# Transformer block with latent attention, gated linear attention and convolutional feed-forward

A Trainium2 kernel in Tile, and a series of changes to it. Each change is traced through the code, then its result is given.

The kernel normalises and modulates 512 latent and 256 context tokens, projects them to compressed queries and keys, and runs eight attention heads in the `e1` block, then gated linear attention and a feed-forward part. Matrix operands are split into a rounded half and a remainder, and `mm3` sums three products of the halves in PSUM. For each head `softmax` writes scores into `p2` tiles from the `q2` tile of `prep_q` and the `kTh` and `kTl` tiles of `prep_k`, and `attend` transposes the probabilities and multiplies them by `VV`. Rotary terms take partitions 64 to 127: `qtab` scales the query rows, and `rot` is copied into the key rows. Tags with a fixed number of slots (`s4` 30, `whi` and `wlo` 4, `p2` 2, `pb` 4) order reuse, and the framework places every wait.

## The inputs

The reference program's inputs, by name, type and shape:

~~~text
x: float32 [1, 512, 1024]
c: float32 [1, 1024]
ctx: float32 [1, 256, 1024]
c_ctx: float32 [1024]
w_ada: float32 [1, 1024, 6144]
b_ada: float32 [1, 6144]
norm1_g: float32 [1, 1024]
w_in: float32 [1, 1024, 4800]
q_norm_g: float32 [1, 384]
w_uq: float32 [1, 384, 768]
kv_norm_g: float32 [1, 256]
w_ukv: float32 [1, 256, 1024]
gla_w_decay: float32 [1, 2, 16, 512]
gla_b_decay: float32 [1, 2, 512]
gla_norm_g: float32 [1, 128]
w_br_mla: float32 [1, 512, 1024]
w_br_gla: float32 [1, 512, 1024]
w_out: float32 [1, 1024, 1024]
norm2_g: float32 [1, 1024]
w_up: float32 [1, 1024, 5632]
conv_w: float32 [1, 3, 3, 2816]
conv_b: float32 [1, 2816]
w_down: float32 [1, 2816, 1024]
final_g: float32 [1024]
~~~

## The kernel

This version passes the check below. Parts that the changes do not touch are left out, as marked.

~~~python
from contextlib import ExitStack
import numpy as np
import concourse.bass as bass
import concourse.tile as tile
from concourse import mybir
from concourse._compat import with_exitstack
F32 = mybir.dt.float32
F32R = mybir.dt.float32r
I32 = mybir.dt.int32
AF = mybir.ActivationFunctionType
ALU = mybir.AluOpType
AX = mybir.AxisListType
T = 512
C = 256
D = 1024
KT = 8
NH = 8
GH = 4
FF = 2816
NF = FF // 128
EPS = 1e-6
ATT_SCALE = 96.0 ** -0.5
GQ_SCALE = 128.0 ** -0.5
CQ, CKV, CKR, CGQ, CGK, CGV, CGR, CLOW, CGA, CGB = (
    0, 384, 640, 672, 1184, 1696, 2208, 2720, 2752, 3776)
ROWS = [("c", 8), ("c_ctx", 8), ("norm1_g", 8), ("b_ada", 48), ("q_norm_g", 3), ("kv_norm_g", 2),
        ("gla_norm_g", 1), ("gla_b_decay", 8), ("norm2_g", 8), ("conv_b", 22)]
ROW0 = {}
_r = 0
# ... lines 30 to 32 left out
NROWS = _r
NROW1 = ROW0["q_norm_g"]
def _constants():
    k = {}
    i = np.arange(128)
    ident = np.eye(128, dtype=np.float32)
    twice_diag = np.ones((128, 128), np.float32) + ident
    below = ((i[:, None] % 64) < i[None, :64]).astype(np.float32)
    sel = np.zeros((128, 2), np.float32)
    sel[0::32, 0] = 1.0
    sel[1::32, 1] = 1.0
    t = np.arange(T)
    inv = (np.float32(10000.0) ** (-np.arange(0, 16, 2, dtype=np.float32) / np.float32(16))).astype(np.float32)
    ar = (t // 64).astype(np.float32)[:, None] * inv
    ac = (t % 64).astype(np.float32)[:, None] * inv
    cos = np.concatenate([np.cos(ar), np.cos(ar), np.cos(ac), np.cos(ac)], 1).astype(np.float32)
    sin = np.concatenate([-np.sin(ar), np.sin(ar), -np.sin(ac), np.sin(ac)], 1).astype(np.float32)
    qt = np.zeros((128, T), np.float32)
    qt[0:64] = ATT_SCALE
    qt[64:96] = cos.T * np.float32(ATT_SCALE)
    qt[96:128] = sin.T * np.float32(ATT_SCALE)
    kt = np.zeros((128, T), np.float32)
    kt[0:32] = cos.T
    kt[32:64] = sin.T
    return np.ascontiguousarray(
        np.concatenate([ident, twice_diag, below, sel, qt, kt], 1).astype(np.float32))
NCONST = 128 * 2 + 64 + 2
@with_exitstack
def block_kernel(ctx: ExitStack, tc: tile.TileContext, p, out):
    nc = tc.nc
    V, A, G, PE, SY = nc.vector, nc.scalar, nc.gpsimd, nc.tensor, nc.sync
    cnt = [0]
    def tl(pool, shape, dt, tag, bufs=None):
        cnt[0] += 1
        kw = {} if bufs is None else {"bufs": bufs}
        return pool.tile(shape, dt, name=f"{tag}_{cnt[0]}", tag=tag, **kw)
    cpool = ctx.enter_context(tc.tile_pool(name="cpool", bufs=1))
    small = ctx.enter_context(tc.tile_pool(name="small", bufs=2))
    s4 = ctx.enter_context(tc.tile_pool(name="s4", bufs=30))
    st = ctx.enter_context(tc.tile_pool(name="st", bufs=4))
    psp = ctx.enter_context(tc.tile_pool(name="psp", bufs=4, space=bass.MemoryType.PSUM))
    A.preload_act_table_set("natural_log_exp_and_others")
    def pb():
        return tl(psp, [128, 512], F32, "pb", 4)
    def p2():
        return tl(psp, [128, 1024], F32, "p2", 2)
    def S4(shape, dt=F32R):
        return tl(s4, shape, dt, "s4")
    def S4f():
        return S4([128, 1024], F32)
    def sm(n, tag, bufs=2):
        return tl(small, [128, n], F32, tag, bufs)
    def raw_tile():
        return tl(st, [128, 1024], F32, "raw", 3)
    def whl():
        return tl(st, [128, 1024], F32R, "whi", 4), tl(st, [128, 1024], F32R, "wlo", 4)
    def f(ap):
        return ap.bitcast(F32)
    def tt(eng, out_, a, b, op):
        return eng.tensor_tensor(out=out_, in0=a, in1=b, op=op)
    def sub(eng, out_, a, b):
        eng.tensor_tensor(out=out_, in0=a, in1=b, op=ALU.subtract)
    def split(hi, lo, src, eng=None):
        A.copy(hi, src)
        sub(eng or G, lo, src, f(hi))
    def mm3(o, sh, sl, mh, ml, first, last):
        PE.matmul(o, lhsT=sh, rhs=mh, start=first, stop=False)
        PE.matmul(o, lhsT=sh, rhs=ml, start=False, stop=False)
        PE.matmul(o, lhsT=sl, rhs=mh, start=False, stop=last)
    def mm(o, a, b, first=True, last=True):
        PE.matmul(o, lhsT=a, rhs=b, start=first, stop=last)
    def k3(t_, k, n):
        return t_[:, 0:k * n].rearrange("p (k n) -> p k n", k=k)
    def grp(ap, a):
        return ap.rearrange("p (a b) -> p a b", a=a)
    def rep(ap, a):
        return ap.rearrange("p (a b) -> p a b", a=1).broadcast_to([ap.shape[0], a, ap.shape[1]])
    def each(ap, n):
        return ap.rearrange("p (a b) -> p a b", b=1).broadcast_to([ap.shape[0], ap.shape[1], n])
    def rstd(ss, n, inv_n):
        v, r, t = sm(n, f"rv{n}"), sm(n, f"rr{n}"), sm(n, f"rt{n}")
        V.tensor_scalar(out=v, in0=ss, scalar1=inv_n, scalar2=EPS, op0=ALU.mult, op1=ALU.add)
        V.tensor_scalar(out=r.bitcast(I32), in0=v.bitcast(I32), scalar1=-0.5, scalar2=1597463007.0,
                        op0=ALU.mult, op1=ALU.add)
        V.tensor_scalar(out=v, in0=v, scalar1=-0.5, scalar2=None, op0=ALU.mult)
        for _ in range(3):
# ... lines 119 to 126 left out
    def rstd_exp(ss, n, inv_n):
# ... lines 128 to 131 left out
        if n == 1:
            V.tensor_scalar(out=t, in0=r, scalar1=r, scalar2=v, op0=ALU.mult, op1=ALU.mult)
            V.tensor_scalar(out=r, in0=t, scalar1=1.5, scalar2=r, op0=ALU.add, op1=ALU.mult)
        else:
            tt(V, t, r, r, ALU.mult)
            tt(V, t, t, v, ALU.mult)
            V.scalar_tensor_tensor(out=r, in0=t, scalar=1.5, in1=r, op0=ALU.add, op1=ALU.mult)
        return r
    def view(name):
        return p[name][0].rearrange("(k p) n -> p k n", p=128)
    w_in, w_ada, w_uq, w_ukv = view("w_in"), view("w_ada"), view("w_uq"), view("w_ukv")
    w_brm, w_brg, w_out, w_up, w_down = (view("w_br_mla"), view("w_br_gla"), view("w_out"), view("w_up"),
                                         view("w_down"))
    def load_cols(w, c0, n=128, k0=0, k1=KT):
        r = raw_tile()
        SY.dma_start(out=k3(r, k1 - k0, n), in_=w[:, k0:k1, c0:c0 + n])
        return r
    def split_w(r, n=1024, eng=None):
        h, l = whl()
        split(h[:, 0:n], l[:, 0:n], r[:, 0:n], eng)
        return h, l
    cst = tl(cpool, [128, NCONST], F32, "cst")
    pcol = tl(cpool, [128, 128], F32, "pcol")
    cwT = tl(cpool, [128, 198], F32, "cwT")
# ... lines 156 to 160 left out
    V.memset(ones, 1.0)
    cstat = tl(cpool, [128, KT, 32], F32, "cstat")
    modsh2 = tl(cpool, [128, 8], F32, "modsh2")
    modsc2 = tl(cpool, [128, 8], F32, "modsc2")
    b1sc = tl(cpool, [128, 8], F32, "b1sc")
    b2sc = tl(cpool, [128, 8], F32, "b2sc")
    def cols(name, j, n):
        return pcol[:, ROW0[name] + j:ROW0[name] + j + n]
    def col(name, j):
        return cols(name, j, 1)
    def mod_part(c0, acc, tile_):
        for k0 in (0, 4):
            r3 = k3(tile_(), 4, 256)
            SY.dma_start(out=r3, in_=w_ada[:, k0:k0 + 4, c0:c0 + 256])
            for k in range(4):
                c_ = cstat[:, k0 + k, 0:1]
                if k0 + k == 0:
                    V.tensor_scalar(out=acc, in0=r3[:, k, :], scalar1=c_, scalar2=None, op0=ALU.mult)
                else:
                    V.scalar_tensor_tensor(out=acc, in0=r3[:, k, :], scalar=c_, in1=acc, op0=ALU.mult, op1=ALU.add)
        return acc
    def mod_small(acc, dst, add_cols, mul_cols):
        ps = pb()
        for i in range(2):
            mm(ps[:, i:i + 1], acc[:, i * 128:(i + 1) * 128], ones[:, 0:1])
        tt(V, dst, ps[:, 0:2], add_cols, ALU.add)
        if mul_cols is not None:
            tt(V, dst, dst, mul_cols, ALU.mult)
    def mod_bcast(acc, dst):
        ps = pb()
        mm(ps[:, 0:256], ones, acc)
        tt(V, dst, dst, ps[:, 0:256], ALU.add)
    hTh = [S4([128, 2, 512]) for _ in range(4)]
    hTl = [S4([128, 2, 512]) for _ in range(4)]
    cTh, cTl = [], []
    def lat(kt, a=0, n=512):
        return hTh[kt // 2][:, kt % 2, a:a + n], hTl[kt // 2][:, kt % 2, a:a + n]
    def cxt(kt, a=0, n=256):
        return cTh[kt // 4][:, kt % 4, a:a + n], cTl[kt // 4][:, kt % 4, a:a + n]
    def tok(kt, t):
        return lat(kt, t * 128, 128) if t < 4 else cxt(kt, (t - 4) * 128, 128)
    def proj(w, ps, tokens=lat, n=512):
        wh, wl = k3(w[0], 8, 128), k3(w[1], 8, 128)
        for k in range(KT):
            h_, l_ = tokens(k)
            mm3(ps[:, 0:n], wh[:, k, :], wl[:, k, :], h_, l_, k == 0, k == 7)
    LF = S4([128, 1024])
    lfs = LF[:, 0:768]
    WD = S4([128, 1024])
    wst, smask = WD[:, 0:512], f(WD)[:, 512:1024]
    oT = [None] * 4
    with tc.tile_pool(name="e1", bufs=1) as e1:
        def EK(n=768, dt=F32):
            return tl(e1, [128, n], dt, "kT", 4)
        def EP():
            return tl(e1, [128, 768], F32, "P", 4)
        qtab = tl(e1, [128, 512], F32, "qtab")
        X0 = tl(e1, [128, 512], F32, "X", 1)
        pk, pk2, pw = X0[:, 0:128], X0[:, 128:256], grp(X0[:, 256:512], 2)
        ktab = tl(e1, [128, 512], F32, "pl", 2)
        V.memset(cstat, 0.0)
        G.memset(f(WD), 0.0)
        def load_rows(eng, name, k):
            src = p[name]
            if name == "c_ctx":
                src = src.rearrange("(a b) -> a b", b=128)
            elif name == "gla_b_decay":
                src = src[0].rearrange("x (a b) -> (x a) b", b=128)
            else:
                src = src.rearrange("x (a b) -> (x a) b", b=128)
            r0 = ROW0[name]
            eng.dma_start(out=pk[r0:r0 + k, :] if r0 < NROW1 else pk2[r0 - NROW1:r0 - NROW1 + k, :], in_=src)
        last = [None]
        def in_turn(out_, in_):
            if last[0] is None:
                last[0] = SY.dma_start(out=out_, in_=in_)
            else:
                with tc.issue_after(last[0].ins):
                    last[0] = SY.dma_start(out=out_, in_=in_)
        def load_ada(j):
            a_, b_ = S4([128, 8, 128], F32), k3(raw_tile(), 8, 128)
            in_turn(a_, w_ada[:, :, j * 128:j * 128 + 128])
            in_turn(b_, w_ada[:, :, 1024 + j * 128:1024 + j * 128 + 128])
            return a_, b_
        kvw = [[S4([128, 4, 256]) for _ in range(2)] for _ in range(2)]
        def load_w(j):
            r = EK()
            in_turn(r[:, 0:640], w_in[:, j, CQ:CQ + 640])
            split(kvw[j // 4][0][:, j % 4, :], kvw[j // 4][1][:, j % 4, :], r[:, 384:640])
            return split_w(r, 384)
        def load_x(t):
            x_t = S4([128, 1024], F32)
            src = p["x"][0, t * 128:(t + 1) * 128, :] if t < 4 else p["ctx"][0, (t - 4) * 128:(t - 3) * 128, :]
            in_turn(x_t, src)
            return x_t
        for i_, (name, k) in enumerate(ROWS):
            load_rows((A if i_ < 4 else G), name, k)
        SY.dma_start(out=cst, in_=p["consts"][:, 0:NCONST])
        xs = [load_x(t) for t in range(2)]
        junk = tl(e1, [128, 1024], mybir.dt.bfloat16, "ph", 2)
        def normalise(t0, n):
            ss = sm(n, f"ssx{n}")
            for t in range(n):
                A.activation(junk, xs[t0 + t], AF.Square, accum_out=ss[:, t:t + 1])
            r_ = rstd_exp(ss, n, 1.0 / D)
            with tc.issue_after(stat.ins):
                for t in range(n):
                    V.tensor_scalar(out=xs[t0 + t], in0=xs[t0 + t], scalar1=r_[:, t:t + 1], scalar2=None, op0=ALU.mult)
# ... lines 269 to 271 left out
        V.tensor_copy(cc, ps0[:, 0:16])
        se, sc_ = sm(16, "se", 1), sm(16, "sc_", 1)
        A.activation(se, cc, AF.Exp, scale=-1.0)
        V.tensor_scalar(out=se, in0=se, scalar1=1.0, scalar2=None, op0=ALU.add)
        V.reciprocal(sc_, se)
        tt(V, cstat[:, :, 0], cc[:, 0:8], sc_[:, 0:8], ALU.mult)
        stat = tt(V, cstat[:, :, 1], cc[:, 8:16], sc_[:, 8:16], ALU.mult)
        ps0 = pb()
        PE.transpose(ps0[:, 0:NROW1], pk[0:NROW1, :], ident[0:NROW1, 0:NROW1])
# ... lines 281 to 300 left out
        def modulated(j, ctx_, t0=0, n=None):
            n = n or (2 if ctx_ else 4)
            tp = pb()
            for t in range(n):
                PE.transpose(tp[:, t * 128:(t + 1) * 128], xs[4 * ctx_ + t0 + t][:, j * 128:(j + 1) * 128], ident)
            ht = EP()
            A.activation(ht[:, 0:128 * n], tp[:, 0:128 * n], AF.Identity, scale=scc[:, j, ctx_:ctx_ + 1],
                         bias=shc[:, j, ctx_:ctx_ + 1])
            h_, l_ = cxt(j) if ctx_ else lat(j, t0 * 128, n * 128)
            V.tensor_copy(h_, ht[:, 0:128 * n])
            sub(G if ctx_ else V, l_, ht[:, 0:128 * n], f(h_))
        def load_misc():
            r = raw_tile()
            r3 = k3(r, 8, 64)
            SY.dma_start(out=r3[:, :, 0:32], in_=w_in[:, :, CKR:CKR + 32])
            SY.dma_start(out=r3[:, :, 32:64], in_=w_in[:, :, CLOW:CLOW + 32])
            mh, ml_ = S4([128, 8, 128]), S4([128, 8, 128])
            src = k3(raw_tile(), 8, 128)
            V.tensor_copy(src[:, :, 0:32], r3[:, :, 0:32])
            sw_o = src[:, :, 32:64].rearrange("p k (a s d) -> p k a s d", a=2, s=2)
            sw_i = r3[:, :, 0:32].rearrange("p k (a s d) -> p k a s d", a=2, s=2)
            lo_o = src[:, :, 64:128].rearrange("p k (x u d) -> p k x u d", x=2, u=2)
            lo_i = r3[:, :, 32:64].rearrange("p k (x d) -> p k x d", x=2)
            for s in range(2):
                V.tensor_copy(sw_o[:, :, :, s, :], sw_i[:, :, :, 1 - s, :])
                V.tensor_copy(lo_o[:, :, :, s, :], lo_i)
            split(mh, ml_, src, V)
            return mh, ml_
        def decay_weights():
            r = raw_tile()
            for d in range(2):
                SY.dma_start(out=r[64 * d:64 * d + 16, 0:512], in_=p["gla_w_decay"][0, d])
            wd2 = S4([128, 2, 512])
            for d in range(2):
                rw = slice(64 * d, 64 * d + 16)
                split(wd2[rw, 0, :], wd2[rw, 1, :], r[rw, 0:512], V)
            for d in range(2):
                rw = slice(64 * d, 64 * d + 16)
                for n in range(3):
                    SY.dma_start(out=f(wst)[64 * d + 16 * n:64 * d + 16 * n + 16, :], in_=f(wd2)[rw, n % 2, :])
        ada = {0: load_ada(0)}
        xs += [load_x(t) for t in range(2, 4)]
# ... lines 343 to 346 left out
        normalise(2, 2)
        accK, accQ, accR = p2(), p2(), pb()
        kb_ = [accK[:, 0:512], accK[:, 512:1024]]
        qb_ = [accQ[:, 0:512], accQ[:, 512:1024], accR]
        def kv_w(j, k):
            return [kvw[j // 4][i][:, j % 4, k * 128:(k + 1) * 128] for i in range(2)]
        def latents(j, a, b):
            h_, l_ = lat(j, a, b - a)
            f_, l8 = j == 0 and a == 0, j == 7
            for k in range(2):
                mm3(kb_[k][:, a:b], *kv_w(j, k), h_, l_, f_, l8)
            for k in range(3):
                ws = slice(k * 128, (k + 1) * 128)
                mm3(qb_[k][:, a:b], wj[j][0][:, ws], wj[j][1][:, ws], h_, l_, f_, l8)
        for half in range(2):
            modulated(0, 0, 2 * half, 2)
            latents(0, 256 * half, 256 * half + 256)
        modulation(1, ada[1])
        for j in range(8):
            if j + 2 < 8:
                ada[j + 2] = load_ada(j + 2)
            if j + 1 < 8:
                wj[j + 1] = load_w(j + 1)
                modulated(j + 1, 0)
            if j + 2 < 8:
                modulation(j + 2, ada[j + 2])
            if j == 5:
                G.dma_start(out=pw[:, 0, :], in_=p["conv_w"][0].rearrange("a b (c d) -> (a b c) d", d=128)[0:128])
                G.dma_start(out=pw[0:70, 1, :], in_=p["conv_w"][0].rearrange("a b (c d) -> (a b c) d", d=128)[128:198])
                G.dma_start(out=qtab, in_=p["consts"][:, NCONST:NCONST + 512])
                G.dma_start(out=ktab[0:64, :], in_=p["consts"][0:64, NCONST + 512:NCONST + 1024])
                mwh, mwl = load_misc()
            if j == 2:
                xs += [load_x(4), load_x(5)]
            if j == 3:
                normalise(4, 2)
                for _ in range(2):
                    cTh.append(S4([128, 4, 256]))
                    cTl.append(S4([128, 4, 256]))
                decay_weights()
            if j >= 4:
                modulated(2 * j - 8, 1)
                modulated(2 * j - 7, 1)
            if j == 6:
                ps1 = pb()
                n2 = NROWS - NROW1
                PE.transpose(ps1[:, 0:n2], pk2[0:n2, :], ident[0:n2, 0:n2])
                V.tensor_copy(pcol[:, NROW1:NROWS], ps1[:, 0:n2])
                ps1 = pb()
# ... lines 396 to 400 left out
        def spread(ps, r_, n):
            for t in range(n):
                mm(ps[:, t * 128:(t + 1) * 128], r_[:, t:t + 1].broadcast_to([128, 128]), ident)
        def squares(banks, n):
            sq = [EK() for _ in banks]
            for i, (s_, b_) in enumerate(zip(sq, banks)):
                A.activation(s_[:, 0:128 * n], b_, AF.Square)
                if i:
                    tt(V, sq[0][:, 0:128 * n], sq[0][:, 0:128 * n], s_[:, 0:128 * n], ALU.add)
            return sq[0]
        def factors(sq, n, width):
            ss = pb()
            for t in range(n):
                mm(ss[:, t:t + 1], sq[:, t * 128:(t + 1) * 128], ones[:, 0:1])
            return rstd_exp(ss[:, 0:n], n, 1.0 / width)
        kvLh, kvLl, kvC = S4([128, 2, 512]), S4([128, 2, 512]), S4([128, 4, 256])
        def kvl(k, t=None):
            if t is None:
                return (kvLh[:, k, :], kvLl[:, k, :]), (kvC[:, k, :], kvC[:, 2 + k, :])
            if t < 4:
                return kvLh[:, k, t * 128:(t + 1) * 128], kvLl[:, k, t * 128:(t + 1) * 128]
            a = (t - 4) * 128
            return kvC[:, k, a:a + 128], kvC[:, 2 + k, a:a + 128]
        def kv_norm(banks, rk, n, i):
            rp = pb()
            spread(rp, rk, n)
            rb = EP()
            A.copy(rb[:, 0:128 * n], rp[:, 0:128 * n])
            for k in range(2):
                kn = EP()
                V.scalar_tensor_tensor(out=kn[:, 0:128 * n], in0=banks[k], scalar=col("kv_norm_g", k),
                                       in1=rb[:, 0:128 * n], op0=ALU.mult, op1=ALU.mult)
                split(*kvl(k)[i], kn[:, 0:128 * n], V)
        mps = [None, None]
        def misc(i):
            mps[i] = pb()
            tokens, n = ((lat, 512), (cxt, 256))[i]
            for k in range(KT):
                h_, l_ = tokens(k)
                mm3(mps[i][:, 0:n], mwh[:, k, :], mwl[:, k, :], h_, l_, k == 0, k == 7)
            for d in range(2):
                src = mps[i][64 + 32 * d:96 + 32 * d, 0:n]
                hi = lfs[64 * d:64 * d + 32, 512 * i:512 * i + n]
                A.copy(hi, src)
                sub(V, lfs[64 * d + 32:64 * d + 64, 512 * i:512 * i + n], src, f(hi))
        VV = [S4([128, 1024]) for _ in range(6)]
        wvh, wvl = S4([128, 1024]), S4([128, 1024])
        wkh, wkl = whl()
        for k in range(2):
            r = raw_tile()
            SY.dma_start(out=r, in_=w_ukv[:, k, :])
            r4 = r.rearrange("p (h s d) -> p h s d", h=8, s=2)
            for s, (h_, l_) in ((1, (wvh, wvl)), (0, (wkh, wkl))):
                hv, lv = grp(h_[:, k * 512:(k + 1) * 512], 8), grp(l_[:, k * 512:(k + 1) * 512], 8)
                A.copy(hv, r4[:, :, s, :])
                sub(G, lv, r4[:, :, s, :], f(hv))
        wqh, wql = [], []
        for k in range(3):
            r = raw_tile()
            SY.dma_start(out=r[:, 0:768], in_=w_uq[:, k, :])
            r3 = grp(r[:, 0:768], 8)
            h_, l_ = whl()
            h3, l3 = grp(h_, 8), grp(l_, 8)
            A.copy(h3[:, :, 0:96], r3)
            sub(G, l3[:, :, 0:96], r3, f(h3[:, :, 0:96]))
            for z in (h3, l3):
                src = f(z)[:, :, 64:96].rearrange("p h (a s d) -> p h a s d", a=2, s=2)
                dst = z[:, :, 96:128].rearrange("p h (a s d) -> p h a s d", a=2, s=2)
                for s in range(2):
                    V.tensor_copy(dst[:, :, :, s, :], src[:, :, :, 1 - s, :])
            wqh.append(h3)
            wql.append(l3)
        kps = [None]
        def prep_q(h):
            qp = pb()
            for k in range(3):
                mm3(qp, wqh[k][:, h, :], wql[k][:, h, :], qch[k], qcl[k], k == 0, k == 2)
            X = tl(e1, [128, 512], F32, "X", 1)
            tt(V, X, qp, qtab, ALU.mult)
            q2 = S4([128, 2, 512])
            V.tensor_copy(q2[:, 0, :], X)
            sub(V, q2[:, 1, :], X, f(q2[:, 0, :]))
            return q2
        def prep_k(h):
            i, pr = h % 2, h // 2
            if i == 0:
                kp = p2()
                for (a, b, n) in ((0, 512, 0), (512, 768, 1)):
                    for k in range(2):
                        ws = slice(k * 512 + pr * 128, k * 512 + (pr + 1) * 128)
                        mh, ml = kvl(k)[n]
                        mm3(kp[:, a:b], wkh[:, ws], wkl[:, ws], mh, ml, k == 0, k == 1)
                kps[0] = kp
            A.copy(kTh[i][0:64, :], kps[0][64 * i:64 * i + 64, 0:768])
            sub(V, kTl[i][0:64, :], kps[0][64 * i:64 * i + 64, 0:768], f(kTh[i][0:64, :]))
        def values(t):
            ps = pb()
            for k in range(2):
                sh, sl = kvl(k, t)
                mm3(ps, sh, sl, wvh[:, k * 512:(k + 1) * 512], wvl[:, k * 512:(k + 1) * 512], k == 0, k == 1)
            v4 = VV[t].rearrange("p (r b d) -> p r b d", r=4, b=4)
            p4 = ps.rearrange("p (r i d) -> p r i d", r=4, i=2)
            A.copy(v4[:, :, 0::3, :], p4)
            sub(V, v4[:, :, 1:3, :], p4, f(v4[:, :, 0::3, :]))
        sqk = squares(kb_, 4)
        accC = pb()
        cb_ = [accC[:, 0:256], accC[:, 256:512]]
        for j in range(8):
            h_, l_ = cxt(j)
            mm3(cb_[0], *kv_w(j, 0), h_, l_, j == 0, False)
            mm3(cb_[1], *kv_w(j, 1), h_, l_, False, j == 7)
        rk = factors(sqk, 4, 256)
        qA, qB, qC = S4([128, 2, 512]), S4([128, 2, 512]), S4([128, 2, 512])
        qch = [qA[:, 0, :], qA[:, 1, :], qC[:, 0, :]]
        qcl = [qB[:, 0, :], qB[:, 1, :], qC[:, 1, :]]
        for k in range(3):
            g_ = col("q_norm_g", k)
            A.activation(qch[k], qb_[k], AF.Copy, scale=g_)
            V.scalar_tensor_tensor(out=qcl[k], in0=qb_[k], scalar=g_, in1=f(qch[k]), op0=ALU.mult, op1=ALU.subtract)
        misc(0)
        kv_norm(kb_, rk, 4, 0)
        sqq = squares(qb_, 4)
        rkc = factors(squares(cb_, 2), 2, 256)
        rq = factors(sqq, 4, 384)
        misc(1)
        kv_norm(cb_, rkc, 2, 1)
        rot, rot2 = EP(), EP()
        tt(V, rot[0:32, 0:512], mps[0][0:32, :], ktab[0:32, :], ALU.mult)
        tt(V, rot2[0:32, 0:512], mps[0][32:64, :], ktab[32:64, :], ALU.mult)
        rbq = pb()
        spread(rbq, rq, 4)
        tt(V, qtab, qtab, rbq, ALU.mult)
        tt(V, rot[0:32, 0:512], rot[0:32, 0:512], rot2[0:32, 0:512], ALU.add)
        A.copy(rot[0:32, 512:768], mps[1][0:32, 0:256])
        kTh, kTl = [EK(768, F32R), EK(768, F32R)], [EK(768, F32R), EK(768, F32R)]
        for i in range(2):
            for a in (64, 96):
                A.copy(kTh[i][a:a + 32, :], rot[0:32, :])
                if i == 0:
                    sub(V, kTl[i][a:a + 32, :], rot[0:32, :], f(kTh[0][a:a + 32, :]))
                else:
                    V.tensor_copy(kTl[i][a:a + 32, :], kTl[0][a:a + 32, :])
        q2s = [prep_q(0)]
        for t in range(2):
            values(t)
        prep_k(0)
        def softmax(h, q2):
            i = h % 2
            P = []
            for n in range(4):
                cs = slice(n * 128, (n + 1) * 128)
                sp = p2()
                for (a, b) in ((0, 512), (512, 768)):
                    mm3(sp[:, a:b], q2[:, 0, cs], q2[:, 1, cs], kTh[i][:, a:b], kTl[i][:, a:b], True, True)
                mx, rs = sm(1, "mx", 4), sm(1, "rs", 4)
                V.tensor_reduce(out=mx, in_=sp[:, 0:768], op=ALU.max, axis=AX.X, negate=True)
                pt = EP()
                A.activation(pt, sp[:, 0:768], AF.Exp, bias=mx, accum_out=rs)
                V.reciprocal(rs, rs)
                G.tensor_scalar(out=pt, in0=pt, scalar1=rs, scalar2=1.0, op0=ALU.mult, op1=ALU.mult)
                P.append(pt)
            return P
        def heads_out(h, po):
            i, pr = h % 2, h // 2
            if i == 0:
                oT[pr] = S4([128, 2, 512])
            rw, ro = slice(64 * i, 64 * i + 64), slice(64 - 64 * i, 128 - 64 * i)
            hi, lo = oT[pr][rw, 0, :], oT[pr][rw, 1, :]
            A.copy(hi, po[rw, :])
            rest = tl(e1, [128, 512], F32, "pl", 2)
            A.copy(rest[rw, :], po[ro, :])
            sub(V, lo, po[rw, :], f(hi))
            tt(G, lo, f(lo), rest[rw, :], ALU.add)
        pend = [None]
        def attend(h, P):
# ... lines 576 to 578 left out
            for half in range(2):
                for kk in range(3):
                    tp = pb()
                    for m in range(2):
                        for n in range(2):
                            PE.transpose(tp[:, m * 256 + n * 128:m * 256 + (n + 1) * 128],
                                         P[2 * half + n][:, (2 * kk + m) * 128:(2 * kk + m + 1) * 128], ident)
                    ph, pl = tl(e1, [128, 512], F32R, "ph", 2), tl(e1, [128, 512], F32R, "pl", 2)
                    c_ = A.copy(ph, tp)
                    if half == 0 and kk == 1 and pend[0] is not None:
                        with tc.issue_after(c_.ins):
                            heads_out(*pend[0])
                    sub(V, pl, tp, f(ph))
                    for m in range(2):
                        kt = 2 * kk + m
                        for x in (ph, pl):
                            mm(po[:, half * 256:(half + 1) * 256], VV[kt][:, vs], x[:, m * 256:(m + 1) * 256],
                               kt == 0 and x is ph, kt == 5 and x is pl)
                    if (h, half, kk) in between:
                        gla_v(0, between.index((h, half, kk)))
# ... lines 599 to 601 left out
        def gla_v_weights(half):
            wv[half] = []
            for k0 in (0, 4):
                r = raw_tile()
                SY.dma_start(out=k3(r, 4, 256), in_=w_in[:, k0:k0 + 4, CGV + half * 256:CGV + half * 256 + 256])
                h_, l_ = split_w(r)
                for k in range(4):
                    wv[half].append((k3(h_, 4, 256)[:, k, :], k3(l_, 4, 256)[:, k, :]))
        def gla_v(half, t):
            if half == 0 and t % 2 == 0:
                glav.append(S4([128, 2, 512], F32))
            ps = pb()
            for k in range(KT):
                sh, sl = tok(k, t)
                mm3(ps[:, 0:256], sh, sl, *wv[half][k], k == 0, k == 7)
            A.copy(glav[t // 2][:, t % 2, half * 256:half * 256 + 256], ps[:, 0:256])
        for h in range(NH):
            P = softmax(h, q2s[h])
            if h == 0:
                for t in range(2, 6):
                    values(t)
                q2s.append(prep_q(1))
            if h + 1 < NH:
                prep_k(h + 1)
            if h + 2 < NH:
                q2s.append(prep_q(h + 2))
            if h == 5:
                gla_v_weights(0)
            attend(h, P)
        heads_out(*pend[0])
        gla_v_weights(1)
        for t in range(6):
            gla_v(1, t)
    def sigmoid(dst, ps):
        A.activation(dst, ps, AF.Exp, scale=-1.0)
        A.activation(dst, dst, AF.Ln, bias=1.0)
        A.activation(dst, dst, AF.Exp, scale=-1.0)
    yT = [None] * GH
    m1 = [None] * 4
    gt1 = S4([128, 1024], F32)
    G.dma_start(out=gt1, in_=p["b_ada"][0:1, 2048:3072].broadcast_to([128, 1024]))
    with tc.tile_pool(name="egl", bufs=1) as eg:
        G.memset(smask, 1.0)
        G.memset(grp(smask, 4)[:, :, 0:1], 0.0)
        one_c = ones[:, 0:1].broadcast_to([128, 256])
        def E2(tag, n, bufs):
            return tl(eg, [128, 2, n], F32, tag, bufs)
        def w2():
            return tl(eg, [128, 512], F32, "w2", 2)
        def proj_kq(h):
            wk = split_w(load_cols(w_in, CGK + h * 128))
            kp = p2()
            proj(wk, kp)
            proj(wk, kp[:, 512:768], cxt, 256)
            gk = tl(eg, [128, 768], F32, "gk", 1)
            A.copy(gk, kp[:, 0:768])
            wq = split_w(load_cols(w_in, CGQ + h * 128))
            qp = pb()
            proj(wq, qp)
            gq = tl(eg, [128, 512], F32, "gq", 1)
            A.activation(gq, qp, AF.Copy, scale=GQ_SCALE)
            return gk, gq
        def decay(h):
            zp, zc = p2(), [pb(), pb()]
            T1, T2, C1, C2 = E2("T1", 512, 2), E2("T2", 512, 2), E2("C1", 256, 1), E2("C2", 256, 1)
            for d in range(2):
# ... lines 668 to 673 left out
            for t1, t2, z in ((T1, T2, z2), (C1, C2, c2)):
                for d in range(2):
                    bd = col("gla_b_decay", 4 * d + h)
                    A.activation(t1[:, d, :], z[d], AF.Abs, bias=bd)
                    V.tensor_scalar(out=t2[:, d, :], in0=z[d], scalar1=bd, scalar2=0.0, op0=ALU.add, op1=ALU.min)
                A.activation(t1, t1, AF.Exp, scale=-1.0)
                A.activation(t1, t1, AF.Ln, bias=1.0)
                sub(V, t2, t2, t1)
            for t1, t2, m in ((T1, T2, smask), (C1, C2, one_c)):
                V.tensor_tensor_scan(out=t1[:, 0, :], data0=m, data1=t2[:, 0, :], initial=0.0, op0=ALU.mult, op1=ALU.add)
# ... lines 684 to 699 left out
        def g8(t_):
            return t_.rearrange("p d (a b) -> p (d a) b", a=4)
        def apply(kq, dec):
            gk, gq = kq
            T1, T2, C1, C2, ml = dec
            Qp, Qi = S4([128, 2, 512], F32), S4([128, 2, 512], F32)
            tt(G, C1, rep(gk[:, 512:768], 2), C1, ALU.mult)
            tt(V, Qp, rep(gq, 2), T1, ALU.mult)
            tt(V, T2, rep(gk[:, 0:512], 2), T2, ALU.mult)
            tt(V, g8(T1), g8(T2), each(ml[:, 2, :], 128), ALU.mult)
            tt(V, g8(Qi), g8(Qp), each(ml[:, 0, :], 128), ALU.mult)
            return Qp, Qi
        ORDER = ([0, 1, 2, 3], [3, 2, 1, 0])
        def vh(h, t):
            return glav[t // 2][:, t % 2, h * 128:(h + 1) * 128]
        def to_tokens(dec):
            T1, T2, C1, C2, ml = dec
            tp, tc_ = p2(), pb()
            for d in range(2):
                for t in range(2):
                    PE.transpose(tc_[:, d * 256 + t * 128:d * 256 + (t + 1) * 128], C1[:, d, t * 128:(t + 1) * 128], ident)
            V.tensor_copy(C2, grp(tc_, 2))
            for d in range(2):
                for t in ORDER[d][:3]:
                    PE.transpose(tp[:, d * 512 + t * 128:d * 512 + (t + 1) * 128], T1[:, d, t * 128:(t + 1) * 128], ident)
            A.copy(T1[:, 0, 0:384], tp[:, 0:384])
            A.copy(T1[:, 1, 128:512], tp[:, 640:1024])
# ... lines 727 to 745 left out
        def output(h, dec, Q, St):
            K = dec[1]
# ... lines 748 to 778 left out
        def gate(h):
            wr = split_w(load_cols(w_in, CGR + h * 128))
            rp = pb()
            proj(wr, rp)
            gr = tl(eg, [128, 512], F32, "gr", 1)
            sigmoid(gr, rp)
            tt(V, gr, rp, gr, ALU.mult)
            return gr
        def gate_out(h, on, gr):
            tp = pb()
            for t in range(4):
                cs = slice(t * 128, (t + 1) * 128)
                PE.transpose(tp[:, cs], on[:, cs], ident)
            V.scalar_tensor_tensor(out=gr, in0=tp, scalar=col("gla_norm_g", 0), in1=gr, op0=ALU.mult, op1=ALU.mult)
            yT[h] = S4([128, 2, 512])
            split(yT[h][:, 0, :], yT[h][:, 1, :], gr, V)
# ... lines 795 to 810 left out
        Q = apply(kq, dec)
        gr = gate(0)
        to_tokens(dec)
        for h in range(GH):
# ... lines 815 to 825 left out
            if h + 1 < GH:
                Q = apply(kq, dec)
# ... lines 828 to 831 left out
    emf = ctx.enter_context(tc.tile_pool(name="emf", bufs=1))
# ... lines 833 to 837 left out
    def load_wo(k):
        r = raw_tile()
        SY.dma_start(out=r, in_=w_out[:, k, :])
        h_, l_ = S4([128, 1024]), S4([128, 1024])
        split(h_, l_, r, V if k in (5, 7) else G)
        wo.append((h_, l_))
    def up_weights(i):
        return split_w(load_cols(w_up, FF + i * 128)), split_w(load_cols(w_up, i * 128))
    def up_mm(w, ps, a, b):
        for w_, p_ in zip(w, ps):
            wh, wl = k3(w_[0], 8, 128), k3(w_[1], 8, 128)
            for k in range(KT):
                mm3(p_[:, a:b], wh[:, k, :], wl[:, k, :], h2h[k // 2][:, k % 2, a:b], h2l[k // 2][:, k % 2, a:b],
                    k == 0, k == 7)
    def mod_fin(j, part):
        if j < 4:
            mod_small(part, modsh2[:, 2 * j:2 * j + 2], cols("b_ada", 24 + 2 * j, 2), None)
        else:
            j2 = 2 * j - 8
            mod_small(part, modsc2[:, j2:j2 + 2], b2sc[:, j2:j2 + 2], cols("norm2_g", j2, 2))
    part = None
    with tc.tile_pool(name="emg", bufs=1) as em_:
# ... lines 860 to 938 left out
    with tc.tile_pool(name="eff", bufs=1) as ef:
# ... lines 940 to 947 left out
            def cw(dy, dx):
                n = ((dy + 1) * 3 + dx + 1) * NF + i
                return cwT[:, n:n + 1]
# ... lines 951 to 984 left out
        def down(k, t, half, w, a=0, n=512):
            cs, hs = slice(t * 128, (t + 1) * 128), slice(half * 512 + a, half * 512 + a + n)
            mm3(acc[t][half][:, a:a + n], hid[k][:, 0, cs], hid[k][:, 1, cs], w[0][:, hs], w[1][:, hs], k == 0,
                k == NF - 1)
        def down_weights(k):
            r = raw_tile()
            SY.dma_start(out=r, in_=w_down[:, k, :])
            return split_w(r)
        NL = 4
# ... lines 994 to 1006 left out
        def residual(eng, t, o_t, a, b, ps):
            tt(V, o_t[:, a:b], ps, gt2[:, a:b], ALU.mult)
            tt(eng, x2[t][:, a:b], x2[t][:, a:b], o_t[:, a:b], ALU.add)
# ... lines 1010 to 1055 left out
TC_KW = {"schedule_with_timeline_sim": True}
_INS = ["x", "c", "ctx", "c_ctx", "w_ada", "b_ada", "norm1_g", "w_in", "q_norm_g", "w_uq", "kv_norm_g", "w_ukv",
        "gla_w_decay", "gla_b_decay", "gla_norm_g", "w_br_mla", "w_br_gla", "w_out", "norm2_g", "w_up", "conv_w",
        "conv_b", "w_down", "final_g"]
def kernel(**inputs):
# ... lines 1061 to 1064 left out
    for name in _INS + ["consts"]:
        a = _constants() if name == "consts" else np.ascontiguousarray(inputs[name])
        arrays[f"in_{name}_dram"] = a
        args[name] = nc.dram_tensor(f"in_{name}_dram", a.shape, mybir.dt.from_np(a.dtype), kind="ExternalInput").ap()
    out = nc.dram_tensor("out_0_dram", (1, T, D), F32, kind="ExternalOutput").ap()
# ... lines 1070 to 1074 left out
~~~

## The check

Each version is built for the chip and then run in the instruction-level simulator with its race detector on. The run must end, and the outputs must be finite and agree with the reference within bounds. A version can fail by a data race (a PSUM bank conflict among them), a semaphore race, a deadlock, NaN or inf, wrong values, a read of memory that it has not written, or a refusal by the build. The simulator fills memory that was never written with NaN and refuses most reads of bytes that still belong to an earlier tile. Tile gives a tile its slot at its first write; tiles of one tag take their slots in the order in which the code first writes them, while other ready work may be reordered; a deadlock over slots is found when the kernel is built.

## Change 1, to the kernel above

~~~diff
--- before.py
+++ after.py
@@ -50,10 +50,8 @@
     qt = np.zeros((128, T), np.float32)
     qt[0:64] = ATT_SCALE
     qt[64:96] = cos.T * np.float32(ATT_SCALE)
-    qt[96:128] = sin.T * np.float32(ATT_SCALE)
-    kt = np.zeros((128, T), np.float32)
-    kt[0:32] = cos.T
-    kt[32:64] = sin.T
+    qt[96:128] = -sin.T * np.float32(ATT_SCALE)
+    kt = np.concatenate([cos.T, cos.T, -sin.T, sin.T], 0).astype(np.float32)
     return np.ascontiguousarray(
         np.concatenate([ident, twice_diag, below, sel, qt, kt], 1).astype(np.float32))
 NCONST = 128 * 2 + 64 + 2
@@ -217,7 +215,7 @@
         qtab = tl(e1, [128, 512], F32, "qtab")
         X0 = tl(e1, [128, 512], F32, "X", 1)
         pk, pk2, pw = X0[:, 0:128], X0[:, 128:256], grp(X0[:, 256:512], 2)
-        ktab = tl(e1, [128, 512], F32, "pl", 2)
+        kcos, ksin = tl(e1, [128, 512], F32, "pl", 2), tl(e1, [128, 512], F32, "pl", 2)
         V.memset(cstat, 0.0)
         G.memset(f(WD), 0.0)
         def load_rows(eng, name, k):
@@ -374,7 +372,8 @@
                 G.dma_start(out=pw[:, 0, :], in_=p["conv_w"][0].rearrange("a b (c d) -> (a b c) d", d=128)[0:128])
                 G.dma_start(out=pw[0:70, 1, :], in_=p["conv_w"][0].rearrange("a b (c d) -> (a b c) d", d=128)[128:198])
                 G.dma_start(out=qtab, in_=p["consts"][:, NCONST:NCONST + 512])
-                G.dma_start(out=ktab[0:64, :], in_=p["consts"][0:64, NCONST + 512:NCONST + 1024])
+                G.dma_start(out=kcos[0:64, :], in_=p["consts"][0:64, NCONST + 512:NCONST + 1024])
+                G.dma_start(out=ksin[0:64, :], in_=p["consts"][64:128, NCONST + 512:NCONST + 1024])
                 mwh, mwl = load_misc()
             if j == 2:
                 xs += [load_x(4), load_x(5)]
@@ -443,6 +442,18 @@
                 hi = lfs[64 * d:64 * d + 32, 512 * i:512 * i + n]
                 A.copy(hi, src)
                 sub(V, lfs[64 * d + 32:64 * d + 64, 512 * i:512 * i + n], src, f(hi))
+        wqh, wql = [], []
+        for k in range(3):
+            r = raw_tile()
+            SY.dma_start(out=r[:, 0:768], in_=w_uq[:, k, :])
+            r3 = grp(r[:, 0:768], 8)
+            h_, l_ = whl()
+            h3, l3 = grp(h_, 8), grp(l_, 8)
+            for (a, b, c) in ((0, 96, 0), (96, 128, 64)):
+                A.copy(h3[:, :, a:b], r3[:, :, c:c + b - a])
+                sub(G, l3[:, :, a:b], r3[:, :, c:c + b - a], f(h3[:, :, a:b]))
+            wqh.append(h3)
+            wql.append(l3)
         VV = [S4([128, 1024]) for _ in range(6)]
         wvh, wvl = S4([128, 1024]), S4([128, 1024])
         wkh, wkl = whl()
@@ -454,27 +465,14 @@
                 hv, lv = grp(h_[:, k * 512:(k + 1) * 512], 8), grp(l_[:, k * 512:(k + 1) * 512], 8)
                 A.copy(hv, r4[:, :, s, :])
                 sub(G, lv, r4[:, :, s, :], f(hv))
-        wqh, wql = [], []
-        for k in range(3):
-            r = raw_tile()
-            SY.dma_start(out=r[:, 0:768], in_=w_uq[:, k, :])
-            r3 = grp(r[:, 0:768], 8)
-            h_, l_ = whl()
-            h3, l3 = grp(h_, 8), grp(l_, 8)
-            A.copy(h3[:, :, 0:96], r3)
-            sub(G, l3[:, :, 0:96], r3, f(h3[:, :, 0:96]))
-            for z in (h3, l3):
-                src = f(z)[:, :, 64:96].rearrange("p h (a s d) -> p h a s d", a=2, s=2)
-                dst = z[:, :, 96:128].rearrange("p h (a s d) -> p h a s d", a=2, s=2)
-                for s in range(2):
-                    V.tensor_copy(dst[:, :, :, s, :], src[:, :, :, 1 - s, :])
-            wqh.append(h3)
-            wql.append(l3)
         kps = [None]
-        def prep_q(h):
-            qp = pb()
+        def q_mm(h, qp):
             for k in range(3):
                 mm3(qp, wqh[k][:, h, :], wql[k][:, h, :], qch[k], qcl[k], k == 0, k == 2)
+        def prep_q(h, qp=None):
+            if qp is None:
+                qp = pb()
+                q_mm(h, qp)
             X = tl(e1, [128, 512], F32, "X", 1)
             tt(V, X, qp, qtab, ALU.mult)
             q2 = S4([128, 2, 512])
@@ -518,32 +516,36 @@
             A.activation(qch[k], qb_[k], AF.Copy, scale=g_)
             V.scalar_tensor_tensor(out=qcl[k], in0=qb_[k], scalar=g_, in1=f(qch[k]), op0=ALU.mult, op1=ALU.subtract)
         misc(0)
+        sqq = squares(qb_, 4)
+        q01 = p2()
+        q_mm(0, q01[:, 0:512])
         kv_norm(kb_, rk, 4, 0)
-        sqq = squares(qb_, 4)
         rkc = factors(squares(cb_, 2), 2, 256)
+        q_mm(1, q01[:, 512:1024])
         rq = factors(sqq, 4, 384)
+        kv_norm(cb_, rkc, 2, 1)
         misc(1)
-        kv_norm(cb_, rkc, 2, 1)
+        kTh, kTl = [EK(768, F32R), EK(768, F32R)], [EK(768, F32R), EK(768, F32R)]
+        prep_k(0)
         rot, rot2 = EP(), EP()
-        tt(V, rot[0:32, 0:512], mps[0][0:32, :], ktab[0:32, :], ALU.mult)
-        tt(V, rot2[0:32, 0:512], mps[0][32:64, :], ktab[32:64, :], ALU.mult)
+        tt(V, rot[0:64, 0:512], mps[0][0:64, :], kcos[0:64, :], ALU.mult)
+        for a in (0, 32):
+            tt(V, rot2[32 - a:64 - a, 0:512], mps[0][a:a + 32, :], ksin[a:a + 32, :], ALU.mult)
         rbq = pb()
         spread(rbq, rq, 4)
         tt(V, qtab, qtab, rbq, ALU.mult)
-        tt(V, rot[0:32, 0:512], rot[0:32, 0:512], rot2[0:32, 0:512], ALU.add)
-        A.copy(rot[0:32, 512:768], mps[1][0:32, 0:256])
-        kTh, kTl = [EK(768, F32R), EK(768, F32R)], [EK(768, F32R), EK(768, F32R)]
+        tt(V, rot[0:64, 0:512], rot[0:64, 0:512], rot2[0:64, 0:512], ALU.add)
+        A.copy(rot[0:64, 512:768], mps[1][0:64, 0:256])
         for i in range(2):
-            for a in (64, 96):
-                A.copy(kTh[i][a:a + 32, :], rot[0:32, :])
-                if i == 0:
-                    sub(V, kTl[i][a:a + 32, :], rot[0:32, :], f(kTh[0][a:a + 32, :]))
-                else:
-                    V.tensor_copy(kTl[i][a:a + 32, :], kTl[0][a:a + 32, :])
-        q2s = [prep_q(0)]
+            A.copy(kTh[i][64:128, :], rot[0:64, :])
+            if i == 0:
+                sub(V, kTl[i][64:128, :], rot[0:64, :], f(kTh[0][64:128, :]))
+            else:
+                V.tensor_copy(kTl[i][64:128, :], kTl[0][64:128, :])
+        q2s = [prep_q(0, q01[:, 0:512])]
         for t in range(2):
             values(t)
-        prep_k(0)
+        q2s.append(prep_q(1, q01[:, 512:1024]))
         def softmax(h, q2):
             i = h % 2
             P = []
@@ -620,7 +622,6 @@
             if h == 0:
                 for t in range(2, 6):
                     values(t)
-                q2s.append(prep_q(1))
             if h + 1 < NH:
                 prep_k(h + 1)
             if h + 2 < NH:
~~~

The change moves the rotary swap from the query weights to the key side with new `kcos`, `ksin` and `qtab` tables, and computes the first two heads' queries early into `q01`. Two things are to be checked: whether `q01`, the `kp` of `prep_k` and the `sp` of `softmax` always find a free `p2` slot, and whether the signed tables with unswapped `wqh` columns give the same attention scores.

`accK` and `accQ` fill the two `p2` slots. `sqq = squares(qb_, 4)` makes the last read of `accQ` ahead of `q_mm(0, q01[:, 0:512])`, so `q01` takes that slot. `kv_norm(kb_, rk, 4, 0)` ends `accK`, and the `kp` of `prep_k(0)` takes the other. `prep_q(1, q01[:, 512:1024])` ends `q01` before head 0's `softmax`. `kp` stays until `prep_k(1)`, while four `sp` tiles pass in turn through the remaining slot, each ended by its `Exp`. No holder waits on a later tile, so a slot is always found.

Let k be the key's rotary rows and k' their swap, `mps` rows 32 to 63. `rot[0:32]` becomes r = k·cos + k'·sin, and `rot[32:64]` becomes k'·cos − k·sin. The swap negates the signed sine, so the second block is r'. The score gains q·cos·r − q·sin·r'. Exchanging partners in the second sum gives q'·sin·r, the earlier term. Context columns copy k and k', and the same exchange holds there.

Verdict: it passes the check.

Result: the version passed the check.

## Change 2, on top of change 1

~~~diff
--- before.py
+++ after.py
@@ -50,8 +50,10 @@
     qt = np.zeros((128, T), np.float32)
     qt[0:64] = ATT_SCALE
     qt[64:96] = cos.T * np.float32(ATT_SCALE)
-    qt[96:128] = -sin.T * np.float32(ATT_SCALE)
-    kt = np.concatenate([cos.T, cos.T, -sin.T, sin.T], 0).astype(np.float32)
+    qt[96:128] = sin.T * np.float32(ATT_SCALE)
+    kt = np.zeros((128, T), np.float32)
+    kt[0:32] = cos.T
+    kt[32:64] = sin.T
     return np.ascontiguousarray(
         np.concatenate([ident, twice_diag, below, sel, qt, kt], 1).astype(np.float32))
 NCONST = 128 * 2 + 64 + 2
~~~

The change restores the earlier `qt` and `kt` tables in `_constants` and leaves the kernel body that loads `kcos` and `ksin` as it is. Two things are to be checked: whether rows 64 to 127 of `kt` hold the signed sines that `ksin` must supply, and whether the sign of `qtab` rows 96 to 127 suits the unswapped query columns in `wqh`.

`kt = np.zeros((128, T), np.float32)` is filled in rows 0 to 31 with the cosine and in rows 32 to 63 with the sine. The body loads `ksin[0:64, :]` from rows 64 to 127 of `consts`, which are zeros, and `kcos[0:64, :]` from rows 0 to 63, which are cosine then sine. With k the key's rotary rows and k' their swap, `rot[0:32]` becomes k·cos in place of k·cos + k'·sin, and `rot[32:64]` becomes k'·sin in place of k'·cos − k·sin. At token 0, where the sine is 0 and the cosine 1, the second block is 0 although k' is needed. The zeros are loaded data, so nothing unwritten is read.

`wqh` columns 96 to 127 repeat columns 64 to 95 unswapped, since `(96, 128, 64)` copies them straight. For those columns the rotation needs −sin on `qtab` rows 96 to 127, and the restored table has +sin. Context keys, copied into `rot[0:64, 512:768]` as k and k' without a table, show it alone: the score gets +q·sin·k' where −q·sin·k' belongs. Latent and context scores are both wrong.

Verdict: it gives wrong values.

Result: the version gave wrong values.

~~~text
output 0 (1, 512, 1024): relative error 2.917e-01 (under 2e-2 is asked for); farthest at (0, 61, 816): -1.050058126449585 for 2.6737844944000244
~~~

## Change 3, to the kernel above

~~~diff
--- before.py
+++ after.py
@@ -50,10 +50,8 @@
     qt = np.zeros((128, T), np.float32)
     qt[0:64] = ATT_SCALE
     qt[64:96] = cos.T * np.float32(ATT_SCALE)
-    qt[96:128] = sin.T * np.float32(ATT_SCALE)
-    kt = np.zeros((128, T), np.float32)
-    kt[0:32] = cos.T
-    kt[32:64] = sin.T
+    qt[96:128] = -sin.T * np.float32(ATT_SCALE)
+    kt = np.concatenate([cos.T, cos.T, -sin.T, sin.T], 0).astype(np.float32)
     return np.ascontiguousarray(
         np.concatenate([ident, twice_diag, below, sel, qt, kt], 1).astype(np.float32))
 NCONST = 128 * 2 + 64 + 2
~~~

The change negates the sine rows of `qt` and fills `kt` with two cosine blocks and two signed sine blocks, leaving the kernel body as it is. Two things are to be checked: whether `ktab[32:64, :]` holds the sines by which the swapped key rows are multiplied, and whether the sign of `qtab` rows 96 to 127 suits the swapped query columns in `wqh`.

`kt` is now four blocks of 32 rows: cosine, cosine, negated sine, sine. The body still loads `ktab[0:64, :]` from rows 0 to 63 of `consts`, so `ktab[32:64, :]` receives the second cosine block. With k the key's rotary rows and k' their swap in `mps[0][32:64, :]`, `rot` becomes k·cos and `rot2` becomes k'·cos, and their sum replaces k·cos + k'·sin. At token 0, where the cosine is 1 and the sine 0, the key becomes k + k' although k is needed. The sine blocks lie in rows that the `ktab` load does not reach.

`wqh` columns 96 to 127 are the swap of columns 64 to 95, made with `1 - s`. The rotated query is q·cos + q'·sin, with the sign already inside `sin`. `qt[96:128]` now supplies −sin, so the query becomes q·cos − q'·sin, a rotation by the opposite angle. Context keys are copied into `rot[0:32, 512:768]` without any table, so their scores carry this second fault alone. Everything read is written and finite, but the scores against both key groups are wrong.

Verdict: it gives wrong values.

Result: the version gave wrong values.

~~~text
output 0 (1, 512, 1024): relative error 3.218e-01 (under 2e-2 is asked for); farthest at (0, 277, 998): 1.8498700857162476 for -1.978230595588684
~~~
